# A change to a kernel

A Trainium2 kernel in raw Bass. Each change is traced through the code before it is run; then its result is given, and at the end why.

## The inputs

From the reference program:

~~~python
D_MODEL = 1024
BATCH = 1
SEQ = 512
DEPTH = 1
RET_HEADS = 4
RET_QK_DIM = 128
RET_V_DIM = 256
MLSTM_HEADS = 4
MLSTM_QK_DIM = 128
MLSTM_V_DIM = 256
CONV_WIDTH = 4
CHUNK = 128
ROPE_BASE = 10000.0
N_GROUPS = 4
EXPERTS_PER_GROUP = 8
N_EXPERTS = N_GROUPS * EXPERTS_PER_GROUP
TOP_K = 2
D_EXPERT = 512
MOE_BLOCK = 128
NORM_EPS = 1e-6
RET_QK = RET_HEADS * RET_QK_DIM
RET_V = RET_HEADS * RET_V_DIM
M_QK = MLSTM_HEADS * MLSTM_QK_DIM
M_V = MLSTM_HEADS * MLSTM_V_DIM
IN_SPLITS = (RET_QK, RET_QK, RET_V, RET_V, M_QK, M_QK, M_V, M_V, MLSTM_HEADS, MLSTM_HEADS, D_MODEL, D_MODEL)
D_IN = RET_QK * 2 + RET_V * 2 + M_QK * 2 + M_V * 2 + MLSTM_HEADS * 2 + D_MODEL * 2
kernel_name = "hybrid_retention_mlstm_hmoe"
_drawn_inputs = setup_inputs
def setup_inputs(seed: int = 0) -> dict:
    key = jax.random.key(seed)
    ks = jax.random.split(key, 24)
    L, D = DEPTH, D_MODEL
    def nrm(k, shape, scale):
        return jax.random.normal(k, shape, jnp.float32) * scale
    return {
        "x": nrm(ks[0], (BATCH, SEQ, D), 1.0),
        "norm_mix_w": 1.0 + nrm(ks[1], (L, D), 0.02),
        "w_in": nrm(ks[2], (L, D, D_IN), D ** -0.5),
        "ret_gn_w": 1.0 + nrm(ks[3], (L, RET_V), 0.02),
        "w_ret_branch": nrm(ks[4], (L, RET_V, D), RET_V ** -0.5),
        "mlstm_conv_w": nrm(ks[5], (L, CONV_WIDTH, 1, 2 * M_QK), CONV_WIDTH ** -0.5),
        "mlstm_conv_b": nrm(ks[6], (L, 2 * M_QK), 0.01),
        "b_igate": nrm(ks[7], (L, MLSTM_HEADS), 0.1),
        "b_fgate": jnp.linspace(3.0, 6.0, MLSTM_HEADS, dtype=jnp.float32)[None, :] + nrm(ks[8], (L, MLSTM_HEADS), 0.1),
        "mlstm_gn_w": 1.0 + nrm(ks[9], (L, M_V), 0.02),
        "w_mlstm_branch": nrm(ks[10], (L, M_V, D), M_V ** -0.5),
        "w_out": nrm(ks[11], (L, D, D), D ** -0.5),
        "norm_ffn_w": 1.0 + nrm(ks[12], (L, D), 0.02),
        "w_group": nrm(ks[13], (L, D, N_GROUPS), D ** -0.5),
        "b_group": nrm(ks[14], (L, N_GROUPS), 0.01),
        "w_expert_router": nrm(ks[15], (L, D, N_EXPERTS), D ** -0.5),
        "b_expert_router": nrm(ks[16], (L, N_EXPERTS), 0.01),
        "w_gate": nrm(ks[17], (L, N_EXPERTS, D, D_EXPERT), D ** -0.5),
        "w_up": nrm(ks[18], (L, N_EXPERTS, D, D_EXPERT), D ** -0.5),
        "w_down": nrm(ks[19], (L, N_EXPERTS, D_EXPERT, D), D_EXPERT ** -0.5),
        "norm_final_w": 1.0 + nrm(ks[20], (D,), 0.02),
    }
def setup_inputs(seed=0):
    import zlib
    import numpy as np
    out = dict(_drawn_inputs(seed))
    spreads = {}
    factors = {'ret_gn_w': 16.858,
     'mlstm_conv_b': 4.263,
     'b_igate': 64.0,
     'mlstm_gn_w': 10.724,
     'b_group': 16.979,
     'b_expert_router': 14.912,
     'norm_final_w': 8.726,
     'norm_ffn_w': 5.019}
    for name, (base, spread) in spreads.items():
        noise = np.random.default_rng([zlib.crc32(name.encode()), seed]).standard_normal(out[name].shape)
        drawn = base * np.exp(spread * noise) if base else spread * noise
        out[name] = jnp.asarray(drawn.astype(out[name].dtype))
    for name, factor in factors.items():
        out[name] = (out[name] * factor).astype(out[name].dtype)
    return out
~~~

## The kernel

This version passes the check below. Parts that the changes do not touch are left out, as marked.

~~~python
import concourse.bass as bass
from concourse import mybir
from contextlib import ExitStack
F32 = mybir.dt.float32
F32R = mybir.dt.float32r
F16 = mybir.dt.float16
I32 = mybir.dt.int32
ALU = mybir.AluOpType
ACT = mybir.ActivationFunctionType
AX = mybir.AxisListType
P = 128
T = 512
D = 1024
TT = T // P
KD = D // P
H = 4
DK = 128
DV = 256
DA = DV + 1
NE, NG, EG = 32, 4, 8
FE = 512
KF = FE // P
CAP = 64
ROUNDS = T // CAP
EPS = 1e-6
BIG = 1e30
NO_TOKEN = 1024
KB = 1024
C_RQ, C_RK, C_RV, C_RG = 0, 512, 1024, 2048
C_MQ, C_MK, C_MV, C_MO = 3072, 3584, 4096, 5120
C_IF, C_GR, C_GM = 6144, 6152, 7176
B_RQ, B_RK, B_RV, B_MQ, B_MK, B_MV, B_RG, B_GR, B_GM, B_MO, B_WR, B_WM, B_WO = 0, 1, 2, 4, 5, 6, 8, 10, 12, 14, 16, 18, 20
BLOCKS = 22
IN_COLS = [C_RQ, C_RK, C_RV, C_RV + 512, C_MQ, C_MK, C_MV, C_MV + 512, C_RG, C_RG + 512,
           C_GR, C_GR + 512, C_GM, C_GM + 512, C_MO, C_MO + 512]
CHANNEL_MAJOR = {B_MQ, B_MK, B_GR, B_GR + 1, B_GM, B_GM + 1, B_WR, B_WR + 1, B_WM, B_WM + 1}
MIX_PAIRS = 4 * BLOCKS
RING = 4
LEAD = RING - 1
RSTD_STEPS = 5
MIX_RAW = 3
MOE_RAW = 12
IN_FLIGHT = 4
STAGES = 3 * NE
R_CHUNKS = 2 * STAGES
K_IDENT = 0
K_RMASK = K_IDENT + P
K_NOTYET = K_RMASK + H * P
K_BEFORE = K_NOTYET + P
K_QDEC = K_BEFORE + P
K_SEL64 = K_QDEC + H * P
K_COS = K_SEL64 + CAP
K_SIN = K_COS + TT * 64
K_KDEC = K_SIN + TT * 64
K_SLOT = K_KDEC + H
K_PRIO = K_SLOT + CAP
K_TOK = K_PRIO + NE
K_SELH = K_TOK + TT
K_END = K_SELH + H * P
GAMMA = [1.0 - 2.0 ** (-5.0 - h) for h in range(H)]
def hybrid_block(nc, x, norm_mix_w, w_in, ret_gn_w, w_ret, conv_w, conv_b, b_i, b_f, mlstm_gn_w, w_mlstm, w_out,
                 norm_ffn_w, w_group, b_group, w_router, b_router, w_gate, w_up, w_down, norm_final_w, consts, out):
    ctx = ExitStack()
    with ctx:
        base = -(-nc.sbuf_base // 64) * 64
        def at(name, kib, shape, dt=F32):
            return nc.alloc_sbuf_tensor_at(name, shape, dt, offset=base + int(kib * KB))
        def sem(name):
            return ctx.enter_context(nc.semaphore(name))
# ... lines 70 to 75 left out
        rkT = at("rkT", 48, [P, H, T])
        rkn = at("rkn", 56, [P, TT, 512])
        dT = at("dT", 32, [P, H, T])
        Cst = at("Cst", 40, [P, H, DA])
        retTh = at("retTh", 32, [P, KD, T], F32R)
        retTl = at("retTl", 48, [P, KD, T], F32R)
        mrgTh = at("mrgTh", 32, [P, KD, T], F32R)
        mrgTl = at("mrgTl", 48, [P, KD, T], F32R)
        rvo = at("rvo", 64, [P, TT, D])
        msg = at("msg", 64, [P, 2, 512])
        convx = at("convx", 80, [P, 4, 3 + T])
        rtmp = at("rtmp", 88.25, [P, 2, 512])
        Rst = at("Rst", 88.25, [P, H, DV])
        csg = at("csg", 92.25, [P, T])
        selh = at("selh", 92.25, [H, H * P])
        rsg = at("rsg", 80, [P, 4, 512])
        mrg = at("mrg", 80, [P, KD, T])
        raw_moe = [at(f"raw_moe{s}", k, [P, 4, 512]) for s, k in
                   enumerate([64, 72, 0, 8, 16, 24, 80, 88, 32, 40, 48, 56])]
        wh = at("wh", 96, [P, RING, 2, 512], F32R)
        wl = at("wl", 112, [P, RING, 2, 512], F32R)
        xt = at("xt", 128, [P, TT, D])
        mva = at("mva", 128, [P, TT, H, DA])
        x2 = at("x2", 128, [P, TT, D])
        raw_mix = [at(f"raw_mix{s}", 144.5 + 8 * s, [P, 4, 512]) for s in range(MIX_RAW)]
        h2T = at("h2T", 144.5, [P, KD, T])
        at_slot = at("at_slot", 144.5, [P, 2, TT, P])
        yo = at("yo", 144.5, [CAP, 2, D])
        gs = at("gs", 156.5, [P, 2, KF, P])
        xg = at("xg", 160.5, [CAP, 2, D])
        xs0 = at("xs0", 168.5, [P, TT, D])
        wgh = at("wgh", 168.5, [P, KD, P], F32R)
        wgl = at("wgl", 172.5, [P, KD, P], F32R)
        grow = at("grow", 174.5, [H, 5, T])
        gbc = at("gbc", 184.5, [P, H, T])
        mqT = at("mqT", 168.5, [P, H, T])
        mkT = at("mkT", 176.5, [P, H, T])
# ... lines 113 to 126 left out
        def small(name, shape, dt=F32):
            n = 1
            for s in shape[1:]:
                n *= s
            t = at(name, Small.top, shape, dt)
            Small.top += -(-n * 4 // 32) * 32 / KB
            return t
# ... lines 134 to 143 left out
        rden = small("rden", [P, 2])
        st = small("st", [P, 2, P])
        over = Small.top - 2 * P * 4 / KB
        wk = small("wk", [P, 2, P])
# ... lines 148 to 165 left out
        pj = ctx.enter_context(nc.psum_tensor("pj", [P, 4, 512], F32))
        cb = ctx.enter_context(nc.psum_tensor("cb", [P, 4, 512], F32))
        h_dram = nc.dram_tensor("h_scratch", [T, D], F32).ap()
        x_dram = nc.dram_tensor("x_scratch", [T, D], F32).ap()
# ... lines 170 to 172 left out
        raw_in = [sem(f"raw_in{s}") for s in range(MIX_RAW)]
        moe_in = [sem(f"moe_in{s}") for s in range(MOE_RAW)]
        wh_ok, wl_ok = sem("heads_ready"), sem("tails_ready")
        pair_used = sem("pairs_used")
# ... lines 177 to 181 left out
        xs_ok = [sem("x_scaled_even"), sem("x_scaled_odd")]
        it_ok, r_done, st_in, wrt_ok = sem("slot_numbers_ready"), sem("round_out"), sem("stream_in_dram"), sem("router_weights_ready")
        hT_ps, hTh_ok, hTl_ok = sem("h_turned"), sem("h_heads"), sem("h_tails")
        gwh_ok, gwl_ok, g_ps, grow_a = sem("gate_w_heads"), sem("gate_w_tails"), sem("gates_in_psum"), sem("gate_rows_copied")
# ... lines 186 to 199 left out
        mg_ok, mgh_ok, mgl_ok = sem("merged"), sem("merged_heads"), sem("merged_tails")
        h2_ok, h2_out, h2T_ps, h2T_v, h2T_a = (sem(n) for n in (
            "h2_ready", "h2_in_dram", "h2_turned", "h2T_by_vector", "h2T_by_scalar"))
        lg_ps, e1_in, e1_ok, e2_in, e2_ok, hot_in, pos_ps, hot_ok, tab_ps, tab_ok, cnt_ok = (sem(n) for n in (
# ... lines 204 to 206 left out
        tok_c, w_c, ww_ok, wt_ps, wt_ok, yw_ok = (sem(n) for n in (
            "token_column", "weight_column", "weights_by_expert", "weights_in_psum", "weight_table_ready", "y_weighted"))
        xT_ps, xT_ok, first_used = sem("expert_x_turned"), sem("expert_x_copied"), sem("first_chunks_used")
        g_f, u_f, gs_ok, us_ok, gt_ps, sg_ok, hq_ok, hf_ok, y_f = (sem(n) for n in (
            "gate_full", "up_full", "gate_copied", "up_copied", "gate_up_turned", "gate_sigmoid", "silu_ready", "hidden_ready",
            "y_full"))
        x3_in = [sem(f"x3_in{t}") for t in range(TT)]
        scat_ok, fin_ok, out_in = sem("all_scattered"), sem("out_ready"), sem("out_stored")
        pe_past, pool_past, sp_past = sem("tensor_past_waits"), sem("pool_past_waits"), sem("sync_past_waits")
        block = ctx.enter_context(nc.Block())
        def stage_of(st):
            if st < 2:
                return st, 0
            if st == STAGES - 1:
                return 2, NE - 1
            kind = (st - 2) % 3
            return kind, 1 + (st - 2) // 3 - (kind == 2)
        def wait_chunk_used(eng, r, i, m):
            st, half = divmod(m, 2)
            if half == 0:
                eng.wait_ge(first_used, r * (2 * STAGES) + i * 12 + 2 * st + 2)
            else:
                kind, e = stage_of(st)
                eng.wait_ge((g_f, u_f, y_f)[kind], r * (2 * NE) + i * 4 + 2 * e + 2)
        def wait_mix_pair(eng, q):
            if q % 4 == 3:
                eng.wait_ge(full[3], q // 4 + 1)
            else:
                eng.wait_ge(pair_used, 3 * (q // 4) + q % 4 + 1)
        LOADS = R_CHUNKS // MOE_RAW
        def wait_chunk(eng, r, i, m):
            eng.wait_ge(moe_in[m % MOE_RAW], r * (16 * LOADS) + i * 16 + 16 * (m // MOE_RAW + 1))
        @block.sync
        def _(sp):
            for t in range(TT):
                sp.dma_start(xt[:, t, :], x[0][t * P:(t + 1) * P, :]).then_inc(x_in[t], 16)
            sp.dma_start(kc[:, :], consts[:, 0:K_SELH]).then_inc(c_in, 16)
            sp.dma_start(selh[:, :], consts[0:H, K_SELH:K_END]).then_inc(c_in, 16)
            sp.dma_start(vrow[0:8, :], norm_mix_w.rearrange("l (k p) -> (l k) p", p=P)).then_inc(v_in, 16)
            sp.dma_start(vrow[8:16, :], ret_gn_w.rearrange("l (k p) -> (l k) p", p=P)).then_inc(v_in, 16)
            sp.dma_start(vrow[16:24, :], mlstm_gn_w.rearrange("l (k p) -> (l k) p", p=P)).then_inc(v_in, 16)
            sp.dma_start(vrow[24:32, :], conv_b.rearrange("l (k p) -> (l k) p", p=P)).then_inc(v_in, 16)
            sp.dma_start(vrow[32:64, :], conv_w.rearrange("l w o (k p) -> (l w o k) p", p=P)).then_inc(v_in, 16)
            def mix_chunk(n):
                b, half = divmod(n, 2)
                if b < B_WR:
                    w, c0 = w_in[0], IN_COLS[b]
                else:
                    w, c0 = (w_ret, w_mlstm, w_out)[(b - B_WR) // 2][0], 512 * (b % 2)
                if n >= MIX_RAW:
                    sp.wait_ge(wl_ok, 2 * (n - MIX_RAW) + 2)
                sp.dma_start(raw_mix[n % MIX_RAW][:, :, :],
                             w[512 * half:512 * (half + 1), c0:c0 + 512].rearrange("(k p) n -> p k n", p=P))\
                    .then_inc(raw_in[n % MIX_RAW], 16)
            for n in range(MIX_RAW):
                mix_chunk(n)
            sp.wait_ge(vT, 1)
            sp.dma_start(wgr[:, :, :], w_in[0][:, C_IF:C_IF + 2 * H].rearrange("(k p) n -> p k n", p=P)).then_inc(wg_in, 16)
            sp.dma_start(bif[:, 0:1], b_i.rearrange("l h -> h l")).then_inc(wg_in, 16)
            sp.dma_start(bif[:, 1:2], b_f.rearrange("l h -> h l")).then_inc(wg_in, 16)
            for n in range(MIX_RAW, 2 * BLOCKS):
                if n == 2 * B_WM + 2:
                    sp.wait_ge(tr_ps, 2 * KD)
                    sp.dma_start(x2[:, :, :], x[0].rearrange("(t p) d -> p t d", p=P)).then_inc(xr_in, 16)
                    sp.dma_start(wrow[:, :], norm_ffn_w[0:1, :].to_broadcast([P, D])).then_inc(wr_in, 16)
                    sp.dma_start(wrt[:, :, 0:NG], w_group[0].rearrange("(p k) n -> p k n", k=KD)).then_inc(br_in, 16)
                    sp.dma_start(wrt[:, :, NG:36], w_router[0].rearrange("(p k) n -> p k n", k=KD)).then_inc(br_in, 16)
                    sp.dma_start(nwc[:, :], norm_ffn_w[0].rearrange("(p k) -> p k", k=KD)).then_inc(br_in, 16)
                    sp.dma_start(brt[:, 0:NG], b_group[0:1, :].to_broadcast([P, NG])).then_inc(br_in, 16)
                    sp.dma_start(brt[:, NG:36], b_router[0:1, :].to_broadcast([P, NE])).then_inc(br_in, 16)
                mix_chunk(n)
            def moe_chunk(m, r, i, used):
                kind, e = stage_of(m // 2)
                e, half, s = i * 2 + e, m % 2, m % MOE_RAW
                if used:
                    wait_chunk(sp, r, i, m - IN_FLIGHT)
                    sp.sem_inc(sp_past, 1)
                    if m >= MOE_RAW:
                        wait_chunk_used(sp, r, i, m - MOE_RAW)
                    else:
                        wait_chunk_used(sp, r - 1, 0, m - MOE_RAW + R_CHUNKS)
                if kind == 2:
                    wd = w_down[0][e] if isinstance(e, int) else w_down[0][bass.ds(e, 1)].rearrange("a f d -> (a f) d")
                    sp.dma_start(raw_moe[s][:, :, :].rearrange("p (f c) n -> p f (c n)", f=2),
                                 wd.rearrange("(p f) n -> p f n", f=KF)[:, 2 * half:2 * half + 2, :]).then_inc(moe_in[s], 16)
                else:
                    w = (w_gate, w_up)[kind][0]
                    wg = w[e] if isinstance(e, int) else w[bass.ds(e, 1)].rearrange("a f d -> (a f) d")
                    sp.dma_start(raw_moe[s][:, :, :],
                                 wg.rearrange("(p k) n -> p k n", k=KD)[:, 4 * half:4 * half + 4, :]).then_inc(moe_in[s], 16)
            def round_chunks(r):
                if not isinstance(r, int):
                    for m in range(MOE_RAW):
                        moe_chunk(m, r, 0, True)
                for m in range(MOE_RAW, MOE_RAW + 4):
                    moe_chunk(m, r, 0, True)
                with sp.Fori(0, (R_CHUNKS - MOE_RAW - 4) // 12, 1) as i:
                    for m in range(MOE_RAW + 4, MOE_RAW + 16):
                        moe_chunk(m, r, i, True)
                for m in range(R_CHUNKS - 8, R_CHUNKS):
                    moe_chunk(m, r, 0, True)
            sp.wait_ge(mo_v, 8)
            moe_chunk(0, 0, 0, False)
            moe_chunk(1, 0, 0, False)
            sp.wait_ge(full[3], B_WO)
            for m in range(2, 6):
                moe_chunk(m, 0, 0, False)
            sp.wait_ge(mgl_ok, KD)
            moe_chunk(6, 0, 0, False)
            moe_chunk(7, 0, 0, False)
            for t in range(TT):
                sp.wait_ge(free[t], BLOCKS)
                sp.dma_start(x_dram[t * P:(t + 1) * P, :], x2[:, t, :]).then_inc(st_in, 16)
            sp.wait_ge(full[3], BLOCKS)
            moe_chunk(8, 0, 0, False)
            sp.wait_ge(h2_ok, TT)
            for m in range(9, MOE_RAW):
                moe_chunk(m, 0, 0, False)
            round_chunks(0)
            sp.wait_ge(cnt_ok, 1)
            most = sp.value_load(cnt[0:1, 0:1], min_val=0, max_val=T)
            with sp.Fori(1, ROUNDS, 1) as r:
                with sp.If(most > r * CAP):
                    round_chunks(r)
            sp.dma_start(wrow[:, :], norm_final_w.rearrange("(a d) -> a d", a=1).to_broadcast([P, D])).then_inc(wr_in, 16)
            sp.wait_ge(scat_ok, 1)
            for t in range(TT):
                sp.dma_start(x2[:, t, :], x_dram[t * P:(t + 1) * P, :]).then_inc(x3_in[t], 16)
            for t in range(TT):
                sp.wait_ge(fin_ok, t + 1)
                sp.dma_start(out[0][t * P:(t + 1) * P, :], x2[:, t, :]).then_inc(out_in, 16)
            sp.wait_ge(out_in, 16 * TT)
        @block.tensor
        def _(pe):
            def turn(o, i, k=P):
                return nc.tensor.transpose(o, i, kc[0:k, K_IDENT:K_IDENT + k])
# ... lines 343 to 353 left out
            def mix_half(b, j, half, ah, al):
# ... lines 355 to 359 left out
                for i in (2 * half, 2 * half + 1):
# ... lines 361 to 363 left out
                    for kk in range(2):
                        k = 2 * j + kk
                        if b in CHANNEL_MAJOR:
                            ops = ((wh[:, s, kk, cols], ah[:, k, :]), (wh[:, s, kk, cols], al[:, k, :]), (wl[:, s, kk, cols], ah[:, k, :]))
                        else:
                            ops = ((ah[:, k, cols], wh[:, s, kk, :]), (al[:, k, cols], wh[:, s, kk, :]), (ah[:, k, cols], wl[:, s, kk, :]))
                        for n, (lhsT, rhs) in enumerate(ops):
                            m = nc.tensor.matmul(pj[:, i, :], lhsT, rhs, start=k == 0 and n == 0, stop=k == KD - 1 and n == 2)
                    if j == 3:
# ... lines 373 to 375 left out
            def ret_scores(c, h):
                i, cs = 4 * c + h, slice(c * P, (c + 1) * P)
                if i == 0:
                    pe.wait_ge(rqT_ok, TT)
                    pe.wait_ge(rkT_ok, TT)
                    pe.wait_ge(gb_ok, H)
                elif i >= 2:
                    pe.wait_ge(r_out, i - 1)
                nc.tensor.matmul(cb[:, i % 2, 0:P], rkT[:, h, cs], rqT[:, h, cs], start=True, stop=True).then_inc(r_s, 1)
            def ret_products(c, h):
                i, cs, hv = 4 * c + h, slice(c * P, (c + 1) * P), slice(h * DV, (h + 1) * DV)
                pe.wait_ge(r_st, i + 1)
                m = nc.tensor.matmul(cb[:, i % 2, P:P + DV], st[:, i % 2, :], rvo[:, c, hv], start=True, stop=c == 0)
                if c > 0:
                    pe.wait_ge(r_R, i - 3)
                    m = nc.tensor.matmul(cb[:, i % 2, P:P + DV], rqT[:, h, cs], Rst[:, h, :], start=False, stop=True)
                if c < TT - 1:
                    if i >= 2:
                        pe.wait_ge(r_R, i - 1)
                    m = nc.tensor.matmul(cb[:, 2 + i % 2, 0:DV], rkn[:, c, h * P:(h + 1) * P], rvo[:, c, hv], start=True, stop=True)
                m.then_inc(r_o, 1)
            def ml_scores(c, h):
                i, cs = 4 * c + h, slice(c * P, (c + 1) * P)
                if i == 0:
                    pe.wait_ge(r_out, 16)
                    pe.wait_ge(r_R, 12)
                    pe.wait_ge(mqk_ok, 8)
                elif i >= 2:
                    pe.wait_ge(m_h, i - 1)
                    pe.wait_ge(m_C, min(i - 1, 12))
                nc.tensor.matmul(cb[:, i % 2, 0:P], mkT[:, h, cs], mqT[:, h, cs], start=True, stop=True)
                turn(cb[:, 2 + i % 2, 0:P], mkT[:, h, cs]).then_inc(m_s, 1)
            def ml_products(c, h):
                i, cs = 4 * c + h, slice(c * P, (c + 1) * P)
                pe.wait_ge(m_st, i + 1)
                m = nc.tensor.matmul(cb[:, i % 2, P:P + DA], st[:, i % 2, :], mva[:, c, h, :], start=True, stop=c == 0)
                if c > 0:
                    pe.wait_ge(m_C, i - 3)
                    pe.wait_ge(wq_ok, H)
                    m = nc.tensor.matmul(cb[:, i % 2, P:P + DA], gbc[:, h, cs], Cst[:, h, :], start=False, stop=True)
                pe.wait_ge(m_wk, i + 1)
                if c < TT - 1:
                    m = nc.tensor.matmul(cb[:, 2 + i % 2, P:P + DA], wk[:, i % 2, :], mva[:, c, h, :], start=True, stop=True)
                m.then_inc(m_o, 1)
            def turn_out(n, src):
                if n == 0:
                    pe.wait_ge(m_h, 16)
                    pe.wait_ge(ret_ok, 16)
                elif n >= 4:
                    pe.wait_ge(tr_l, n - 3)
                if n in (8, 12):
                    pe.wait_ge(hm_ok, (n - 4) // 4)
                for t in range(TT):
                    m = turn(cb[:, n % 4, t * P:(t + 1) * P], src(t, n % KD))
                m.then_inc(tr_ps, 1)
            for b in range(BLOCKS):
                act = (hTh, hTl) if b < B_WR else (retTh, retTl) if b < B_WM else (mixTh, mixTl) if b < B_WO else (mrgTh, mrgTl)
                if b == B_RK:
                    pe.wait_ge(gwl_ok, 2)
                    for k in range(KD):
                        for n, (w_, a_) in enumerate(((wgh, hTh), (wgh, hTl), (wgl, hTh))):
                            m = nc.tensor.matmul(cb[:, 3, :], w_[:, k, :], a_[:, k, :], start=k == 0 and n == 0, stop=k == KD - 1 and n == 2)
                    m.then_inc(g_ps, 1)
                if b == B_RV + 1:
# ... lines 440 to 444 left out
                    for h in range(H):
                        sel = selh[:, h * P:(h + 1) * P]
                        nc.tensor.matmul(cb[:, 3, 48 + 4 * h:52 + 4 * h], sel, mprev[:, 0:TT], start=True, stop=True)
                        m = nc.tensor.matmul(cb[:, 3, 64 + 4 * h:68 + 4 * h], sel, grow[:, 4, P - 1:T:P], start=True, stop=True)
                    m.then_inc(gtiny, 1)
                if b == B_WR:
# ... lines 451 to 453 left out
                for j in range(4):
# ... lines 455 to 473 left out
                    if b == B_RV + 1:
# ... lines 475 to 480 left out
                        for h in ((), (0,), (1,), (2, 3))[j]:
                            pe.wait_ge(rkT_ok, h + 1)
                            nc.tensor.matmul(cb[:, h, :], selh[:, h * P:(h + 1) * P], grow[:, 4, :],
                                             start=True, stop=True).then_inc(gb_ps, 1)
                    if B_MQ <= b < B_RG:
                        ret_products(b - B_MQ, j)
                    if B_RG <= b < B_GM:
                        ml_products(b - B_RG, j)
            def turn_stream(t):
                pe.wait_ge(free[t], BLOCKS)
                for half in range(2):
                    bank = cb[:, 2 * t + half, :] if t < 2 else pj[:, 2 * t + half - TT, :]
                    for k in range(4):
                        m = turn(bank[:, k * P:(k + 1) * P], x2[:, t, 4 * half + k:D:KD])
                    m.then_inc(h2T_ps, 1)
            def logits(t):
                pe.wait_ge(h2T_v, t + 1)
                pe.wait_ge(h2T_a, t + 1)
                for k in range(KD):
                    m = nc.tensor.matmul(cb[:, 0, t * 36:(t + 1) * 36], h2T[:, k, t * P:(t + 1) * P], wrt[:, k, :], start=k == 0, stop=k == KD - 1)
                return m
# ... lines 502 to 511 left out
            for t in range(TT + 1):
                for t2 in range(min(t + 1, TT)):
                    m = nc.tensor.matmul(cb[:, 1, t * NE:(t + 1) * NE], (before16 if t2 == t else ones16)[:, :], hot16[:, t2 * NE:(t2 + 1) * NE],
                                         start=t2 == 0, stop=t2 == min(t, TT - 1))
            m.then_inc(pos_ps, 1)
            def turn_x(E, par, n):
                if E is not None:
                    pe.wait_ge(xT_ok, E)
                pe.wait_ge(gat[par], n * 16 + 16)
                pe.sem_inc(pe_past, 1)
                for k in range(KD):
                    m = turn(cb[:, 0, k * CAP:(k + 1) * CAP], xg[:, par, k * P:(k + 1) * P], CAP)
                m.then_inc(xT_ps, 1)
            def gate_or_up(r, i, E, par, m, up):
                if not up:
                    pe.wait_ge(xT_ok, E + 1)
                if not isinstance(E, int) or E > 0:
                    pe.wait_ge((gs_ok, us_ok)[up], E)
                for half in range(2):
                    raw = raw_moe[(m + half) % MOE_RAW]
                    wait_chunk(pe, r, i, m + half)
                    pe.sem_inc(pe_past, 1)
                    for k in range(4):
                        a = k % 2
                        mm = nc.tensor.matmul(pj[a * CAP:(a + 1) * CAP, up, :], xT[par][:, 4 * half + k, :], raw[:, k, :],
                                              start=half == 0 and k < 2, stop=half == 1 and k >= 2)
                        if k >= 2:
                            mm.then_inc((g_f, u_f)[up] if half else first_used, 1)
            def turn_gu(E, par):
                pe.wait_ge(gs_ok, E + 1)
                pe.wait_ge(us_ok, E + 1)
                pe.wait_ge(hf_ok, E + 1)
                for a in range(2):
                    for f in range(KF):
                        m = nc.tensor.matmul(cb[:, 1, (a * KF + f) * CAP:(a * KF + f + 1) * CAP], us[:, f, :] if a else gs[:, par, f, :],
                                             kc[:, K_SEL64:K_SEL64 + CAP], start=True, stop=True)
                m.then_inc(gt_ps, 1)
            def down(r, i, E, par, m):
                pe.wait_ge(hf_ok, E + 2)
                pe.wait_ge(yw_ok, E + 1)
                for half in range(2):
                    raw = raw_moe[(m + half) % MOE_RAW]
                    wait_chunk(pe, r, i, m + half)
                    pe.sem_inc(pe_past, 1)
                    for f in range(2):
                        for a in range(2):
                            mm = nc.tensor.matmul(pj[a * CAP:(a + 1) * CAP, 2 + par, :], hf[:, 2 * half + f, :], raw[:, 2 * f + a, :],
                                                  start=half == 0 and f == 0, stop=half == 1 and f == 1)
                            if f == 1:
                                mm.then_inc(y_f if half else first_used, 1)
            def moe_round(r):
                E0, n0 = r * NE, r * (NE // 2)
                pe.wait_ge(hot_ok, r + 1)
                tab = cb[0:CAP, 2, 0:NE]
                for n in range(2 * TT):
                    m = nc.tensor.matmul(tab, at_slot[:, n // TT, n % TT, 0:CAP], what[:, n // TT, n % TT, :], start=n == 0, stop=n == 2 * TT - 1)
                m.then_inc(tab_ps, 1)
                turn_x(None if isinstance(r, int) else E0, 0, n0)
                gate_or_up(r, 0, E0, 0, 0, 0)
                turn_x(E0 + 1, 1, n0)
                pe.wait_ge(ww_ok, 1)
                for n in range(2 * TT):
                    m = nc.tensor.matmul(cb[:, 3, 0:NE], at_slot[:, n // TT, n % TT, :], rt[:, 1 + n // TT, (n % TT) * NE:(n % TT + 1) * NE], start=n == 0, stop=n == 2 * TT - 1)
                m.then_inc(wt_ps, 1)
                gate_or_up(r, 0, E0, 0, 2, 1)
                def expert(i, e, par, m, last):
                    E = E0 + i * 2 + e
                    turn_gu(E - 1, 1 - par)
                    gate_or_up(r, i, E, par, m, 0)
                    if not last:
                        turn_x(E + 1, 1 - par, n0 + i + (e + 1) // 2)
                    gate_or_up(r, i, E, par, m + 2, 1)
                    down(r, i, E - 1, 1 - par, m + 4)
                with pe.Fori(0, NE // 2 - 1, 1) as i:
                    expert(i, 1, 1, 4, False)
                    expert(i, 2, 0, 10, False)
                expert(0, NE - 1, 1, R_CHUNKS - 8, True)
                turn_gu(E0 + NE - 1, 1)
                down(r, 0, E0 + NE - 1, 1, R_CHUNKS - 2)
            moe_round(0)
            pe.wait_ge(cnt_ok, 1)
            most = pe.value_load(cnt[0:1, 0:1], min_val=0, max_val=T)
            with pe.Fori(1, ROUNDS, 1) as r:
                with pe.If(most > r * CAP):
                    moe_round(r)
        @block.scalar
        def _(act):
            chain = [0]
            def own(ins):
                chain[0] += 1
                ins.then_inc(a_own, 1)
                act.wait_ge(a_own, chain[0])
            def mix_head(q):
                n = q // 2
                act.wait_ge(raw_in[n % MIX_RAW], 16 * (n // MIX_RAW + 1))
                if q >= RING:
                    wait_mix_pair(act, q - RING)
                nc.scalar.activation(wh[:, q % RING, :, :], raw_mix[n % MIX_RAW][:, 2 * (q % 2):2 * (q % 2) + 2, :], ACT.Copy).then_inc(wh_ok, 1)
            def root(n, width, c=0):
                act.wait_ge(var_ok, n + 1)
                nc.scalar.activation(stat[:, 1, c:c + width], stat[:, 0, c:c + width], ACT.Sqrt).then_inc(root_ok, 1)
# ... lines 613 to 631 left out
            def bank_copy(b, i, dst):
                act.wait_ge(full[i], b + 1)
                nc.scalar.activation(dst, pj[:, i, :], ACT.Copy).then_inc(free[i], 1)
            def ret_output(i):
                c, h = divmod(i, 4)
                act.wait_ge(r_o, i + 1)
                if i >= 1:
                    act.wait_ge(r_out, i)
                nc.scalar.activation(rsq[:, :], cb[:, i % 2, P:P + DV], ACT.Square, accum_out=ssq[:, i:i + 1])
                nc.scalar.activation(rvo[:, c, h * DV:(h + 1) * DV], cb[:, i % 2, P:P + DV], ACT.Copy).then_inc(r_out, 1)
            def ml_output(i):
                c, h = divmod(i, 4)
                act.wait_ge(m_rc, i + 1)
                nc.scalar.activation(mva[:, c, h, 0:DV], cb[:, i % 2, P:P + DV], ACT.Copy, scale=rden[:, i % 2:i % 2 + 1]).then_inc(m_h, 1)
            def out_head(n):
                act.wait_ge(tr_ps, n + 1)
                if n == KD:
                    wait_mix_pair(act, 4 * B_WR - 1)
                nc.scalar.activation((retTh, mixTh)[n // KD][:, n % KD, :], cb[:, n % 4, :], ACT.Identity, scale=vcol[:, 8 + n:9 + n]).then_inc(tr_h, 1)
            for b in range(BLOCKS + 1):
                p = b - 1
                for i in range(4):
# ... lines 654 to 675 left out
                    if p in (B_GR, B_GR + 1, B_GM, B_GM + 1):
                        dst, ct = (mrg, 4 * (p - B_GR) + i) if p < B_GM else (sgm, 4 * (p - B_GM) + i)
                        act.wait_ge(full[i], p + 1)
                        if p == B_GR and i == 0:
# ... lines 680 to 765 left out
            def square(t):
                act.wait_ge(free[t], BLOCKS)
                nc.scalar.activation(h2[:, t, :], x2[:, t, :], ACT.Square, accum_out=ssq[:, t:t + 1]).then_inc(sq_ok, 1)
            def stream_copy(t):
                act.wait_ge(h2T_ps, 2 * t + 2)
                bank = cb[:, 2 * t + 1, :] if t < 2 else pj[:, 2 * t + 1 - TT, :]
                nc.scalar.activation(h2T[:, 4:8, t * P:(t + 1) * P], bank.rearrange("p (k n) -> p k n", k=4), ACT.Copy).then_inc(h2T_a, 1)
            square(0)
# ... lines 774 to 791 left out
            def gate_copy(E, par):
                act.wait_ge(g_f, E * 2 + 2)
                nc.scalar.activation(gs[:, par, :, :], pj[:, 0, :].rearrange("p (m f) -> p f m", f=KF), ACT.Copy).then_inc(gs_ok, 1)
            def gate_sigmoid(E):
                act.wait_ge(gt_ps, E + 1)
                nc.scalar.activation(sg[:, :], cb[:, 1, 0:KF * CAP], ACT.Sigmoid).then_inc(sg_ok, 1)
            def y_out(E, par):
                act.wait_ge(w_c, E + 1)
                act.wait_ge(out_ok, E + 1)
                act.wait_ge(y_f, E * 2 + 2)
                for a in range(2):
                    m = nc.scalar.activation(yo[:, par, a * 512:(a + 1) * 512], pj[a * CAP:(a + 1) * CAP, 2 + par, :], ACT.Copy,
                                             scale=w_now[a * CAP:(a + 1) * CAP, par:par + 1])
                m.then_inc(yw_ok, 1)
            def moe_round(r):
                E0 = r * NE
                gate_copy(E0, 0)
                def expert(i, e, par, first=False):
                    E = E0 + i * 2 + e
                    if not first:
                        y_out(E - 2, par)
                    gate_sigmoid(E - 1)
                    gate_copy(E, par)
                expert(0, 1, 1, True)
                with act.Fori(0, NE // 2 - 1, 1) as i:
                    expert(i, 2, 0)
                    expert(i, 3, 1)
                y_out(E0 + NE - 2, 0)
                gate_sigmoid(E0 + NE - 1)
                y_out(E0 + NE - 1, 1)
            moe_round(0)
            act.wait_ge(cnt_ok, 1)
            most = act.value_load(cnt[0:1, 0:1], min_val=0, max_val=T)
            with act.Fori(1, ROUNDS, 1) as r:
                with act.If(most > r * CAP):
                    moe_round(r)
            nc.scalar.activation(stat[:, 1, 0:TT], stat[:, 0, 0:TT], ACT.Sqrt)
# ... lines 829 to 833 left out
        def _(dve):
            chain = [0]
            def own(ins):
                chain[0] += 1
                ins.then_inc(v_own, 1)
                dve.wait_ge(v_own, chain[0])
            V = nc.vector
            def mix_tail(q):
                dve.wait_ge(wh_ok, q + 1)
                n = q // 2
                V.tensor_tensor(wl[:, q % RING, :, :], raw_mix[n % MIX_RAW][:, 2 * (q % 2):2 * (q % 2) + 2, :],
                                wh[:, q % RING, :, :].bitcast(F32), ALU.subtract).then_inc(wl_ok, 1)
            def rstd(n, squares, width, dim, c=0):
                v, s, y, z = (stat[:, a, c:c + width] for a in range(4))
                V.tensor_scalar(v, squares, 1.0 / dim, EPS, ALU.mult, ALU.add).then_inc(var_ok, 1)
                dve.wait_ge(root_ok, n + 1)
                own(V.reciprocal(y, s))
                own(V.tensor_tensor(z, y, y, ALU.mult))
                dve.wait_ge(var_ok, n + 1)
                own(V.tensor_tensor(z, z, v, ALU.mult))
                own(V.tensor_scalar(z, z, -0.5, 1.5, ALU.mult, ALU.add))
                own(V.tensor_tensor(y, y, z, ALU.mult))
# ... lines 856 to 873 left out
            def rq_turned(t):
                dve.wait_ge(rqT_ps, t + 1)
                V.tensor_tensor(rqT[:, :, t * P:(t + 1) * P], cb[:, t, :].rearrange("p (h l) -> p h l", h=H),
                                kc[:, K_QDEC:K_QDEC + H * P].rearrange("p (h l) -> p h l", h=H), ALU.mult).then_inc(rqT_ok, 1)
            def ret_masked(i):
                dve.wait_ge(r_s, i + 1)
                V.tensor_tensor(st[:, i % 2, :], cb[:, i % 2, 0:P], kc[:, K_RMASK + (i % 4) * P:K_RMASK + (i % 4 + 1) * P], ALU.mult).then_inc(r_st, 1)
            def ret_state(i):
                c, h = divmod(i, 4)
                if c == TT - 1:
                    return
                dve.wait_ge(r_o, i + 1)
                if c == 0:
                    V.tensor_copy(Rst[:, h, :], cb[:, 2 + i % 2, 0:DV]).then_inc(r_R, 1)
                else:
                    V.scalar_tensor_tensor(Rst[:, h, :], Rst[:, h, :], GAMMA[h] ** P, cb[:, 2 + i % 2, 0:DV], ALU.mult, ALU.add).then_inc(r_R, 1)
            def ml_weighted(i):
                c, h = divmod(i, 4)
                dve.wait_ge(m_s, i + 1)
                V.tensor_tensor(st[:, i % 2, :], cb[:, i % 2, 0:P], dT[:, h, c * P:(c + 1) * P], ALU.mult).then_inc(m_st, 1)
            def ml_state(i):
                c, h = divmod(i, 4)
# ... lines 896 to 906 left out
            def merged_tail(ct):
                dve.wait_ge(mgh_ok, ct + 1)
                V.tensor_tensor(mrgTl[:, ct, :], mrg[:, ct, :], mrgTh[:, ct, :].bitcast(F32), ALU.subtract).then_inc(mgl_ok, 1)
            def out_tail(n):
                dve.wait_ge(tr_h, n + 1)
                V.scalar_tensor_tensor((retTl, mixTl)[n // KD][:, n % KD, :], cb[:, n % 4, :], vcol[:, 8 + n:9 + n],
                                       (retTh, mixTh)[n // KD][:, n % KD, :].bitcast(F32), ALU.mult, ALU.subtract).then_inc(tr_l, 1)
            for b in range(BLOCKS + 1):
# ... lines 915 to 971 left out
                if b == B_RV + 1:
                    dve.wait_ge(gtiny, 1)
                    V.tensor_copy(gcol[:, :, :], cb[:, 3, 0:80].rearrange("p (a n) -> p a n", a=5)).then_inc(gcol_ok, 1)
                    dve.wait_ge(gcol_ok, 1)
                    last = gcol[:, 4, :].rearrange("p (h c) -> p c h", h=H)
                    V.scalar_tensor_tensor(gex[:, 0, :], gcol[:, 1, :], -1.0, gcol[:, 2, :], ALU.mult, ALU.subtract)
                    V.tensor_tensor(gex[:, 1, :].rearrange("p (c h) -> p c h", h=H), gcol[:, 0, :].rearrange("p (c h) -> p c h", h=H), last, ALU.subtract)
                    V.tensor_tensor(gex[:, 2, :].rearrange("p (c h) -> p c h", h=H), gcol[:, 3, :].rearrange("p (h c) -> p c h", h=H), last, ALU.subtract).then_inc(gex_in, 1)
                if b == B_RG:
                    dve.wait_ge(r_out, 16)
# ... lines 982 to 1046 left out
            for t in range(TT):
                dve.wait_ge(h2T_ps, 2 * t + 1)
                bank = cb[:, 2 * t, :] if t < 2 else pj[:, 2 * t - TT, :]
                V.tensor_copy(h2T[:, 0:4, t * P:(t + 1) * P], bank.rearrange("p (k n) -> p k n", k=4)).then_inc(h2T_v, 1)
            dve.wait_ge(sq_ok, 4 * TT)
# ... lines 1052 to 1058 left out
            def tiles(a, n):
                return rt[:, a, 0:TT * n].rearrange("p (t n) -> p t n", n=n)
            def first_best(score, best, n, a_, b_):
                x_, y_ = tiles(a_, n), rt[:, b_, 0:TT]
                own(V.tensor_tensor(x_, score, best.unsqueeze(2).to_broadcast([P, TT, n]), ALU.is_equal))
                own(V.tensor_tensor(x_, x_, kc[:, K_PRIO + NE - n:K_PRIO + NE].unsqueeze(1).to_broadcast([P, TT, n]), ALU.mult))
                own(V.reduce_max(y_, x_, AX.X))
                own(V.tensor_tensor(x_, x_, y_.unsqueeze(2).to_broadcast([P, TT, n]), ALU.is_equal))
# ... lines 1067 to 1111 left out
            def x_copy(E, par):
                dve.wait_ge(xT_ps, E + 1)
                V.tensor_copy(xT[par][:, :, :].rearrange("p k n -> p (k n)"), cb[:, 0, :]).then_inc(xT_ok, 1)
            def up_copy(E):
                dve.wait_ge(u_f, E * 2 + 2)
                V.tensor_copy(us[:, :, :], pj[:, 1, :].rearrange("p (m f) -> p f m", f=KF)).then_inc(us_ok, 1)
            def hidden(E):
                dve.wait_ge(sg_ok, E + 1)
                V.tensor_tensor(sg[:, :], cb[:, 1, 0:KF * CAP], sg[:, :], ALU.mult).then_inc(hq_ok, 1)
                dve.wait_ge(hq_ok, E + 1)
                if not isinstance(E, int) or E > 0:
                    dve.wait_ge(y_f, E * 2)
                V.tensor_tensor(hf[:, :, :].rearrange("p f n -> p (f n)"), cb[:, 1, KF * CAP:2 * KF * CAP], sg[:, :], ALU.mult).then_inc(hf_ok, 1)
            def moe_round(r):
                E0, n0 = r * NE, r * (NE // 2)
                if not isinstance(r, int):
                    dve.wait_ge(r_done, r)
                    dve.wait_ge(it_ok, r)
                    V.tensor_scalar(iot[:, :], iot[:, :], float(CAP), None, ALU.add).then_inc(it_ok, 1)
                    dve.wait_ge(it_ok, r + 1)
                else:
                    V.tensor_copy(iot[:, :].rearrange("p (a s) -> p a s", a=2), kc[:, K_SLOT:K_SLOT + CAP].unsqueeze(1).to_broadcast([P, 2, CAP])).then_inc(it_ok, 1)
                    dve.wait_ge(it_ok, 1)
                V.tensor_tensor(at_slot[:, :, :, :].rearrange("p k t s -> p (k t) s"), pos[:, :, :].rearrange("p k t -> p (k t)").unsqueeze(2).to_broadcast([P, 2 * TT, P]),
                                iot[:, :].unsqueeze(1).to_broadcast([P, 2 * TT, P]), ALU.is_equal).then_inc(hot_ok, 1)
                dve.wait_ge(tab_ps, r + 1)
                V.tensor_scalar(tok_tab[:, :], cb[0:CAP, 2, 0:NE], float(NO_TOKEN), None, ALU.add).then_inc(tab_ok, 1)
                if isinstance(r, int):
                    weights()
                x_copy(E0, 0)
                x_copy(E0 + 1, 1)
                dve.wait_ge(wt_ps, r + 1)
                V.tensor_copy(w_tab[:, :], cb[:, 3, 0:NE]).then_inc(wt_ok, 1)
                up_copy(E0)
                def expert(i, e, par, last=False):
                    E = E0 + i * 2 + e
                    hidden(E - 1)
                    if not last:
                        x_copy(E + 1, 1 - par)
                    up_copy(E)
                with dve.Fori(0, NE // 2 - 1, 1) as i:
                    expert(i, 1, 1)
                    expert(i, 2, 0)
                expert(0, NE - 1, 1, True)
                hidden(E0 + NE - 1)
            moe_round(0)
            most = dve.value_load(cnt[0:1, 0:1], min_val=0, max_val=T)
            with dve.Fori(1, ROUNDS, 1) as r:
                with dve.If(most > r * CAP):
                    moe_round(r)
            dve.wait_ge(wr_in, 32)
# ... lines 1163 to 1167 left out
        def _(pool):
# ... lines 1169 to 1176 left out
            def own(ins):
                chain[0] += 1
                ins.then_inc(p_own, 1)
                pool.wait_ge(p_own, chain[0])
            def rotate(t, src, done):
# ... lines 1182 to 1192 left out
                nc.gpsimd.tensor_tensor(xx[:, :, 0, :], a_[:, :, 0, :], b_[:, :, 0, :], ALU.subtract)
                last = nc.gpsimd.tensor_tensor(xx[:, :, 1, :], a_[:, :, 1, :], b_[:, :, 1, :], ALU.add)
                return last
            pool.wait_ge(c_in, 32)
# ... lines 1197 to 1207 left out
            pool.wait_ge(zero_ok, 4)
            def gather(E, e, par, reused=True):
                if reused:
                    pool.wait_ge(xT_ps, E - 1)
                pool.sem_inc(pool_past, 1)
                pool.tensor_copy(tok_now[:, par:par + 1], tok_tab[:, e:e + 1] if isinstance(e, int) else tok_tab[:, bass.ds(e, 1)]).then_inc(tok_c, 1)
                pool.wait_ge(tok_c, E + 1)
                pool.sem_inc(pool_past, 1)
                pool.indirect_dma_start(xg[:, par, :], None, h_dram, bass.IndirectOffsetOnAxis(ap=tok_now[:, par:par + 1], axis=0),
                                        bounds_check=T - 1, oob_is_err=False).then_inc(gat[par], 16)
            def scatter(E, e, par, first=False):
                if not first:
                    pool.wait_ge(sca, E * 16)
# ... lines 1221 to 1228 left out
                pool.indirect_dma_start(x_dram, bass.IndirectOffsetOnAxis(ap=tok_out[:, :], axis=0), yo[:, par, :], None,
                                        bounds_check=T - 1, oob_is_err=False, compute_op=ALU.add).then_inc(sca, 16)
            def moe_round(r):
                E0, first = r * NE, isinstance(r, int)
                def stage(i, e, par, first=False):
                    if not (isinstance(i, int) and e > NE - 4):
                        gather(E0 + i * 2 + (e + 3), i * 2 + (e + 3), 1 - par)
                    scatter(E0 + i * 2 + (e - 1), i * 2 + (e - 1), 1 - par, first)
                pool.wait_ge(tab_ok, r + 1)
                for e in range(4):
                    gather(E0 + e, e, e % 2, e >= 2)
                pool.wait_ge(wt_ok, r + 1)
                pool.wait_ge(st_in, 16 * TT)
                stage(0, 1, 1, first)
                stage(0, 2, 0)
                with pool.Fori(0, NE // 2 - 3, 1) as i:
                    stage(i, 3, 1)
                    stage(i, 4, 0)
                for e in range(NE - 3, NE):
                    stage(0, e, e % 2)
                scatter(E0 + NE - 1, NE - 1, 1)
                pool.wait_ge(sca, (E0 + NE) * 16)
                pool.sem_inc(r_done, 1)
            moe_round(0)
# ... lines 1253 to 1282 left out
_INS = ['x', 'norm_mix_w', 'w_in', 'ret_gn_w', 'w_ret_branch', 'mlstm_conv_w', 'mlstm_conv_b', 'b_igate', 'b_fgate',
        'mlstm_gn_w', 'w_mlstm_branch', 'w_out', 'norm_ffn_w', 'w_group', 'b_group', 'w_expert_router',
        'b_expert_router', 'w_gate', 'w_up', 'w_down', 'norm_final_w']
def kernel(**inputs):
# ... lines 1287 to 1292 left out
    for name in _INS:
        a = _np.ascontiguousarray(inputs[name])
        arrays[f"in_{name}_dram"] = a
        args.append(nc.dram_tensor(f"in_{name}_dram", a.shape, _mybir.dt.from_np(a.dtype), kind="ExternalInput").ap())
    arrays["in_consts_dram"] = constants()
    args.append(nc.dram_tensor("in_consts_dram", arrays["in_consts_dram"].shape, F32, kind="ExternalInput").ap())
    args.append(nc.dram_tensor("out_0_dram", (1, T, D), F32, kind="ExternalOutput").ap())
# ... lines 1300 to 1303 left out
~~~

## The check

Each version is built for the chip and then run in the instruction-level simulator with its race detector on. The run must end, and the outputs must be finite and agree with the reference within bounds. A version can fail by a data race, a semaphore race, a deadlock, NaN or inf, wrong values, a read of memory that it has not written, or a refusal by the build. The simulator fills memory that was never written with NaN and refuses most reads of bytes that still belong to an earlier tile. The race detector takes semaphore waits and drains, with what follows from them, as order. Queue order serves between TensorE's matmuls and transposes, except in the row-tile case below; on another engine it does not order a compute instruction's write after an earlier compute instruction's read, whatever the distance. It also counts as data races, when nothing orders them, two engines on one PSUM bank and 32-partition quadrant, reads included; two matmuls from different row tiles of one tiling mode into one bank and quadrant; and two Pool instructions in which different Q7 cores both read or both write the same 16 partitions, the cores being counted from each operand's start partition. A wait on an engine's compute instruction covers its earlier compute instructions. Most reads of SBUF or PSUM bytes last written under another tensor's name are refused, padding included.

## Change 1, to the kernel above

~~~diff
--- before.py
+++ after.py
@@ -39,10 +39,11 @@
 LEAD = RING - 1
 RSTD_STEPS = 5
 MIX_RAW = 3
-MOE_RAW = 12
+MOE_RAW = 18
 IN_FLIGHT = 4
 STAGES = 3 * NE
 R_CHUNKS = 2 * STAGES
+TURNS = (R_CHUNKS - MOE_RAW - 4) // MOE_RAW
 K_IDENT = 0
 K_RMASK = K_IDENT + P
 K_NOTYET = K_RMASK + H * P
@@ -91,7 +92,7 @@
         rsg = at("rsg", 80, [P, 4, 512])
         mrg = at("mrg", 80, [P, KD, T])
         raw_moe = [at(f"raw_moe{s}", k, [P, 4, 512]) for s, k in
-                   enumerate([64, 72, 0, 8, 16, 24, 80, 88, 32, 40, 48, 56])]
+                   enumerate([64, 72, 0, 8, 16, 24, 80, 88, 32, 40, 48, 56, 96, 104, 112, 120, 128, 136])]
         wh = at("wh", 96, [P, RING, 2, 512], F32R)
         wl = at("wl", 112, [P, RING, 2, 512], F32R)
         xt = at("xt", 128, [P, TT, D])
@@ -224,18 +225,19 @@
         def wait_chunk_used(eng, r, i, m):
             st, half = divmod(m, 2)
             if half == 0:
-                eng.wait_ge(first_used, r * (2 * STAGES) + i * 12 + 2 * st + 2)
+                eng.wait_ge(first_used, r * (2 * STAGES) + i * MOE_RAW + 2 * st + 2)
             else:
                 kind, e = stage_of(st)
-                eng.wait_ge((g_f, u_f, y_f)[kind], r * (2 * NE) + i * 4 + 2 * e + 2)
+                eng.wait_ge((g_f, u_f, y_f)[kind], r * (2 * NE) + i * (MOE_RAW // 3) + 2 * e + 2)
         def wait_mix_pair(eng, q):
             if q % 4 == 3:
                 eng.wait_ge(full[3], q // 4 + 1)
             else:
                 eng.wait_ge(pair_used, 3 * (q // 4) + q % 4 + 1)
-        LOADS = R_CHUNKS // MOE_RAW
         def wait_chunk(eng, r, i, m):
-            eng.wait_ge(moe_in[m % MOE_RAW], r * (16 * LOADS) + i * 16 + 16 * (m // MOE_RAW + 1))
+            s = m % MOE_RAW
+            loads = (R_CHUNKS - 1 - s) // MOE_RAW + 1
+            eng.wait_ge(moe_in[s], r * (16 * loads) + i + 16 * (m // MOE_RAW + 1))
         @block.sync
         def _(sp):
             for t in range(TT):
@@ -277,14 +279,17 @@
                 mix_chunk(n)
             def moe_chunk(m, r, i, used):
                 kind, e = stage_of(m // 2)
-                e, half, s = i * 2 + e, m % 2, m % MOE_RAW
+                e, half, s = i * (MOE_RAW // 6) + e, m % 2, m % MOE_RAW
                 if used:
-                    wait_chunk(sp, r, i, m - IN_FLIGHT)
+                    if m >= IN_FLIGHT:
+                        wait_chunk(sp, r, i * 16, m - IN_FLIGHT)
+                    else:
+                        wait_chunk(sp, r - 1, 0, m - IN_FLIGHT + R_CHUNKS)
                     sp.sem_inc(sp_past, 1)
                     if m >= MOE_RAW:
                         wait_chunk_used(sp, r, i, m - MOE_RAW)
                     else:
-                        wait_chunk_used(sp, r - 1, 0, m - MOE_RAW + R_CHUNKS)
+                        wait_chunk_used(sp, r - 1, 0, (R_CHUNKS - 1 - s) // MOE_RAW * MOE_RAW + s)
                 if kind == 2:
                     wd = w_down[0][e] if isinstance(e, int) else w_down[0][bass.ds(e, 1)].rearrange("a f d -> (a f) d")
                     sp.dma_start(raw_moe[s][:, :, :].rearrange("p (f c) n -> p f (c n)", f=2),
@@ -300,10 +305,10 @@
                         moe_chunk(m, r, 0, True)
                 for m in range(MOE_RAW, MOE_RAW + 4):
                     moe_chunk(m, r, 0, True)
-                with sp.Fori(0, (R_CHUNKS - MOE_RAW - 4) // 12, 1) as i:
-                    for m in range(MOE_RAW + 4, MOE_RAW + 16):
+                with sp.Fori(0, TURNS, 1) as i:
+                    for m in range(MOE_RAW + 4, 2 * MOE_RAW + 4):
                         moe_chunk(m, r, i, True)
-                for m in range(R_CHUNKS - 8, R_CHUNKS):
+                for m in range(TURNS * MOE_RAW + MOE_RAW + 4, R_CHUNKS):
                     moe_chunk(m, r, 0, True)
             sp.wait_ge(mo_v, 8)
             moe_chunk(0, 0, 0, False)
@@ -318,9 +323,12 @@
                 sp.wait_ge(free[t], BLOCKS)
                 sp.dma_start(x_dram[t * P:(t + 1) * P, :], x2[:, t, :]).then_inc(st_in, 16)
             sp.wait_ge(full[3], BLOCKS)
-            moe_chunk(8, 0, 0, False)
+            for m in range(8, 16):
+                moe_chunk(m, 0, 0, False)
             sp.wait_ge(h2_ok, TT)
-            for m in range(9, MOE_RAW):
+            sp.wait_ge(h2T_ps, 2 * TT)
+            sp.wait_ge(st_in, 16 * TT)
+            for m in range(16, MOE_RAW):
                 moe_chunk(m, 0, 0, False)
             round_chunks(0)
             sp.wait_ge(cnt_ok, 1)
@@ -529,7 +537,7 @@
                     pe.wait_ge((gs_ok, us_ok)[up], E)
                 for half in range(2):
                     raw = raw_moe[(m + half) % MOE_RAW]
-                    wait_chunk(pe, r, i, m + half)
+                    wait_chunk(pe, r, i * (6 * 16 * 6 // MOE_RAW), m + half)
                     pe.sem_inc(pe_past, 1)
                     for k in range(4):
                         a = k % 2
@@ -551,7 +559,7 @@
                 pe.wait_ge(yw_ok, E + 1)
                 for half in range(2):
                     raw = raw_moe[(m + half) % MOE_RAW]
-                    wait_chunk(pe, r, i, m + half)
+                    wait_chunk(pe, r, i * (6 * 16 * 6 // MOE_RAW), m + half)
                     pe.sem_inc(pe_past, 1)
                     for f in range(2):
                         for a in range(2):
@@ -574,18 +582,18 @@
                     m = nc.tensor.matmul(cb[:, 3, 0:NE], at_slot[:, n // TT, n % TT, :], rt[:, 1 + n // TT, (n % TT) * NE:(n % TT + 1) * NE], start=n == 0, stop=n == 2 * TT - 1)
                 m.then_inc(wt_ps, 1)
                 gate_or_up(r, 0, E0, 0, 2, 1)
-                def expert(i, e, par, m, last):
-                    E = E0 + i * 2 + e
+                def expert(i, e, m, last=False):
+                    E, par = E0 + i * 6 + e, e % 2
                     turn_gu(E - 1, 1 - par)
                     gate_or_up(r, i, E, par, m, 0)
                     if not last:
-                        turn_x(E + 1, 1 - par, n0 + i + (e + 1) // 2)
+                        turn_x(E + 1, 1 - par, n0 + i * 3 + (e + 1) // 2)
                     gate_or_up(r, i, E, par, m + 2, 1)
                     down(r, i, E - 1, 1 - par, m + 4)
-                with pe.Fori(0, NE // 2 - 1, 1) as i:
-                    expert(i, 1, 1, 4, False)
-                    expert(i, 2, 0, 10, False)
-                expert(0, NE - 1, 1, R_CHUNKS - 8, True)
+                with pe.Fori(0, (NE - 2) // 6, 1) as i:
+                    for e in range(1, 7):
+                        expert(i, e, 6 * e - 2)
+                expert(0, NE - 1, R_CHUNKS - 8, True)
                 turn_gu(E0 + NE - 1, 1)
                 down(r, 0, E0 + NE - 1, 1, R_CHUNKS - 2)
             moe_round(0)
~~~

### Trace

1. The diff, hunk by hunk.
 - Constants: `MOE_RAW` 12 to 18; new `TURNS = (192-18-4)//18 = 9`.
 - `raw_moe`: six more 8 KiB slots at 96, 104, 112, 120, 128, 136 KiB.
 - `wait_chunk_used`: strides `i * 18` and `i * 6`.
 - `wait_chunk`: per-slot load count, and `i` now added as raw increments.
 - `moe_chunk`: expert `i * 3 + e`; the first wait is split for m < 4; last chunk of the slot in the previous round.
 - `round_chunks`: loop of `TURNS`, 18 chunks each, plus a tail.
 - Preload on sync: chunks 8 to 15 after `full[3]`, then 16 and 17 after `h2_ok`, `h2T_ps`, `st_in`.
 - Tensor: `wait_chunk` with `i * (6*16*6//18)`, and an expert loop of six experts per trip.

2. Chunk arithmetic on sync. Chunks 18..21 are issued first, then trips i=0..8 with m=22..39 cover 22+18i..39+18i, so 22..183. The tail starts at 9*18+18+4 = 184 and runs to 191. All 192 chunks are covered. The slot of chunk m+18i is m%18, as coded.

3. Expert index in the loop. `stage_of` gives kind (st-2)%3 and e = 1+(st-2)//3-(kind==2). Eighteen chunks are 9 stages, three experts, so `i * 3` is right. For m=22, st=11: kind 0, e=4. At i=8, chunk 166, st=83: kind 0, e=28 = 24+4. For m=39, st=19: kind 2, e=5; at i=8, 29; st=91: (89)%3=2, e=1+29-1=29. The special last stage, st=95, is only in the tail. The largest loop stage is 91, so no special case falls inside.

4. Does the used-wait carry right values? It is called with m-18 and i. Even chunk: `first_used` target i*18+2*st+2 for st=(m-18)/2. Each stage's first half adds 2, nine stages per trip, 18. Right. Odd chunk: g_f rises by 2 per expert, three experts give 6 = 18//3. For m-18=4..21, st=2..10. Kind 2 at st=4: e=1+0-1=0, the down of expert 0, y_f target 2. Right. Stages 0 and 1 occur only for m=18..21, outside the loop. Is `first_used` order the stage order? Tensor executes gate0, up0, gate1, up1, down0, which matches stage_of.

5. Tensor `wait_chunk` in the loop. Each trip takes six experts, 36 chunks, two loads of every slot, 32 increments. 6*16*6//18 = 576//18 = 32. Right. `expert(i, e, 6*e-2)`: e=1 gives m=4, e=2 gives 10, e=6 gives 34; down uses m+4, up to 39. Trips are 30//6 = 5, experts 1..30, then 31 with m=R_CHUNKS-8=184. At i=4, e=6: E=30, m=34+144=178: st 89, kind 0, e=1+29=30. Right. Last down is 190. Slots are (m+half)%18, and 36i keeps them. Trip middle, i=2, e=3: m=16+72=88, slot 16 by either reading; target 64+16*(16//18+1)=80; chunk 88 is load 88//18=4, the fifth, 80. Right.

6. Semaphore totals per round. `loads = (191-s)//18+1`: s=0..11 gives 11 (191-11=180, 180//18=10), s=12 gives 179//18+1=10. 11*12+10*6 = 192. The round base r*16*loads is right for each s. For tensor, m%18 is a compile-time s. For the sync loop wait, `wait_chunk(sp, r, i*16, m-4)`: m-4=18..35, target 16i+32; each sync trip adds 16 per slot. Right. Outside the loops i is 0.

7. Cross-round waits on sync. For m<4, `wait_chunk(sp, r-1, 0, m+188)`: chunk 188 has s=8, m//18+1=11, target (r-1)*176+176. All of the prior round's loads of it. Right. For m≥4, m-4 in this round. For the used wait: (191-s)//18*18+s: s=0 gives 180, s=12 gives 9*18+12=174, s=17 gives 173//18=9, 179. Chunk 190 (s=10): 10*18+10=190, st 95, kind 2, e 31: even half, first_used (r-1)*192+192. 191: y_f (r-1)*64+64. Right. The moe_chunk expert index with i=0 is fine.

8. Can a semaphore wait be met by different increments? Each slot holds one in-flight DMA: chunk m+18 waits for use of m, and use follows the full landing. `IN_FLIGHT` also stays 4 in the loop.
 The detector might object to waits on `moe_in[s]` when later increments arrive before the waiter. Tensor waits for chunk n at target 16k; the next load of slot s follows tensor's matmul using n, which is after that wait. Sync's wait for m-4 precedes m in program order and the slot's next load is m+14, so it is ordered as well. For gate/up, both banks' rows a=0 and a=1 increment `first_used`, +2, then the wait for exact st. Does `first_used` run ahead before sync waits? It is monotone, with value conditions on one engine; a ge wait stays satisfied, and increments come in order from tensor. `sp_past` and `pe_past` mark passed waits.

9. What waits did the old `MOE_RAW` lean on for deadlock? Sync preload: chunks 0..17 without use. With 18 slots tensor always has more loaded ahead than before. Chunk m waits for use of m-18 and landing of m-4. Tensor's use of m-18 needs only chunks up to m-18. No cycle there.

10. Preload waits: `h2_ok` 4, `h2T_ps` 2*TT=8 (turn_stream increments twice per t, four t: 8), `st_in` 64. `st_in` increments come from the x_dram stores just issued by sync, so 64 is reachable. Tensor's turn_stream itself waits only on `free[t]`, and h2 production does not depend on sync past `full[3]`, as the printed lines show (wrt, wrow are issued before). No deadlock. The six preload chunks 8..15 go out at once without an in-flight bound; separate semaphores hold them.

11. Memory of the new slots. 96..128 KiB are `wh` (RING 4 × 2 × 512 × 4 = 16 KiB) and `wl` (16 KiB, 112..128). Chunks 12..15 write them after `full[3] >= BLOCKS` = 22. That is the last block's bank 3 being full; mix_half for b=21 is issued with half 0 and 1, i in 0..3. Bank 3 completes last, at k=7 for i=3, and TensorE matmuls complete in order, as the Trainium skill's TensorE page states. So all reads of wh and wl are done. Writers: act's `wh` writes precede pe's reads through waits, dve's `wl` likewise, and `wl` subtraction reads `wh`; wl_ok precedes pe's use. Closed.
 Slots 8..11 (32..56 KiB) hold `mrgTh` and `mrgTl`: 32..64. Chunk 8 at 32 was already after `full[3]`; chunks 9..11 at 40, 48, 56 formerly waited for `h2_ok`.

12. Why did chunks 9..11 wait for `h2_ok`? What lives at 40..64 after the mixing? `mrgTh` 32..48 and `mrgTl` 48..64 are read only by tensor in B_WO. `h2` has its allocation in lines 70 to 75 or 113 to 126, which are left out. In `square`, `h2[:, t, :]` is written by scalar as scratch of [P, TT, D], 16 KiB. Does a printed name give its place? `wrow` and `h2` are not printed. Among the printed names, 144.5 `h2T` (16 KiB, to 160.5), `gs` 156.5, `xg` 160.5 (8 KiB), `xs0` 168.5 (16 KiB). Slots 2..5 (0..32) are loaded after `full[3] >= B_WO`, so `h2` is not in 0..32 since `square` runs after block 21. Slots 0, 1, 6, 7 (64..96) are loaded before `h2_ok` too. At 96..128 `wh`, `wl` end; at 128..144 is `x2`. The spots left for a 16 KiB `h2` are 96..128, 32..64 above slot 8, or above 160.5.

13. The old code held chunks 9..11 (40, 48, 56) for `h2_ok`, while 8 (32..40) went at `full[3]`. One reading is `h2` at 40..56, or something spanning 40..64, written by scalar's `square` and vector between `full[3]` and `h2_ok`. The new code issues 9..11 straight after `full[3] >= BLOCKS`, with no wait on `h2_ok`. If `h2` or `wrow` lies in 40..64, DMA writes race with it. Another reading is that the hold only paced the DMA queue: 8 and then 9..11 would be a bandwidth choice against the h2 store. But `h2T_ps`-style pacing has no bearing, and the hold sits exactly between slots 8 and 9.

14. Which is more probable? After `full[3] >= B_WO`, chunks 2..5 went out, six in all with 0 and 1, then 6, 7 after `mgl_ok`, each a memory-driven wait: 80..96 is `mrg`, freed by `mgl_ok`; 0..32 is the mixTh/hTh range, freed by block B_WO; 64..80 by `mo_v`. All three are memory reasons. By that pattern `h2_ok` also stands for memory, freeing 40..64, where a 16 KiB `h2` at 40 or 48 fits the region exactly between 32..40 and 64. The new hunk keeps `h2_ok` for chunks 16 and 17, whose region is `x2` at 128..144, read by `turn_stream` (`h2T_ps`), by the stores (`st_in`) and by the scaling that makes `h2` (`h2_ok`). That is again memory-driven, and there the wait is complete provided h2 is the last reader.

15. Later use of `x2` against slots 16 and 17: `sp.dma_start(x2[:, t, :], x_dram...)` comes after `scat_ok`, so after all rounds, when every chunk has been used by tensor. x2 is rewritten before it is read, under its own name. `mva` and `xt` at 128 end before x2's own load. `mva` reaches 144.0625 KiB, beyond 144, no matter. Closed.

16. The `h2` location against 96..128 as an alternative. If `h2` were there, the old ring would not have needed `h2_ok` for 9..11, and the new chunks 12..15 would collide instead. With `h2` in either place the hoisted loads meet `square(t)`, which starts on `free[t] >= BLOCKS`, and the h2 scaling. Only a location above 160.5 avoids both: 168.5..184.5 is shared by `xs0`, `mqT`, `mkT` and could hold it, while `wgh`, `grow`, `gbc` are dead by then. The squares are scratch there and `xs0` has the same [P, TT, D] shape. The allocation lines are left out, so this cannot be closed.

17. Weighing. All counts, targets, experts and slots come out right in the first, middle and last trips. The one undecided point is whether 40..64 or 96..128 still hold `h2` between `full[3] >= BLOCKS` and `h2_ok`. The careful wait added for 16 and 17, tied to `x2` exactly, suggests the author moved 9..15 knowing the map. `hTh`/`hTl`, `mixTh`/`mixTl` fill 0..32, and the region 168.5 upward has room for a late `h2`. The old position of `h2_ok` speaks the other way but can also be pacing, since four chunks of 256 KiB each would queue ahead of the h2 stores. The forecast leans to a pass, with a data race on `h2` as the chief alternative. The riskiest new accesses are the loads into 96..128, closed against `wh`/`wl` by `sp.wait_ge(full[3], BLOCKS)`, and those into 128..144, closed by `h2_ok`, `h2T_ps` and `st_in`.

Verdict before the run: it passes the check (chance of passing: 66 in 100).

### Result

The version passed the check. It also gave the right result on a Trainium2 chip.

## Why change 1 passed

A near version failed with a data race:

~~~text
RaceCondition: Single-core race (core 0)
WRITE(raw_moe17_89) without proper synchronization with prior op READ(x2_94) which is PE instruction #2454, but this WRITE is only synchronized with PE instructions through #2453. The current op is SDMA packets on HWDGE queue of SP (qSPDynamicHW) engines 0,1,2,3,4,5,6,7,8,9,10,11,12,13,14,15 (#86 on engine 0).
Prior Instruction I-3716 :  PE Matmult out=[dt.float32@pj_set+1536:[[2048, 128], [1, 128]]] in=[dt.float32@kc_121_set:[[2088, 128], [1, 128]], dt.float32@x2_94_set+3076:[[4096, 128], [8, 128]]] start_tensor_calc=True stop_tensor_calc=True is_transpose=True tile_size=(128, 128) tile_position=(0, 0) 
[cut]
~~~

From that version to this one:

~~~diff
--- before.py
+++ after.py
@@ -327,4 +327,5 @@
                 moe_chunk(m, 0, 0, False)
             sp.wait_ge(h2_ok, TT)
+            sp.wait_ge(h2T_ps, 2 * TT)
             sp.wait_ge(st_in, 16 * TT)
             for m in range(16, MOE_RAW):
~~~

`x2` starts at 128 KiB and spans 16 KiB. Slots 16 and 17, at 128 and 136 KiB, now overlay it exactly. Before chunks 16 and 17 are loaded, `x2` is still read by the DMAs to `x_dram`, by `square` on Scalar, by Vector's scaling that makes `h2` and by Tensor's `turn_stream`.

`turn_stream` increments `h2T_ps` after the fourth transpose of each half, so eight increments cover all four tiles. `sp.wait_ge(h2T_ps, 2 * TT)` is a wait for 8, past the last read.

The near version lacks only that line. Its message names the write of `raw_moe17` against a PE transpose reading `x2_94_set+3076` into `pj_set+1536`. Element 3076 is tile 3 (3072) plus 4, and 1536 is bank 3. That is `t = 3`, half 1, `k = 0`. Sync was ordered only through #2453, likely the last transpose of half 0, and the op named is #2454. So `h2_ok` and `st_in` do not cover the last half.

The rule comes from the message: the DMA needs an order after the earlier read, and a wait on other readers that have not themselves waited for Tensor's last reads gives those none. In the old kernel no raw slot lay on `x2`. The counts also hold: the Tensor loop advances 36 chunks, two loads or 32 increments per slot; the sync loop advances 18, one load or 16.

The trace in hindsight. The forecast was right. Steps 14 and 17 decided it, naming `h2T_ps` for slots 16 and 17. False steps:
- 7: "173//18=9"; 191-17 is 174, quotient still 9.
- 10: "six preload chunks 8..15"; there are eight.
- 12: "read only by tensor"; `merged_tail` also reads `mrgTh`.
- 14: "`h2_ok` also stands for memory, freeing 40..64"; chunks 9..15 now go before that wait and the run shows no race.
- 17: "four chunks of 256 KiB each"; a chunk is 128 × 2048 × 4 bytes, 1 MiB, and 9..11 are three.

Step 10's independence of h2 production, step 11's placement of the `full` increment, steps 12 to 14 and 16 on where `h2` lies, and step 17's 0..32 map rested on left-out lines. The result settles that 40..64 and 96..128 KiB are free by then.

To carry over. When new DMA buffers overlay a tensor still in use, list each engine and DMA that reads it and check that the load waits for the last read of each; here Tensor's last transposes needed their own wait beside `h2_ok` and `st_in`.
